# A change to a kernel

A Trainium2 kernel in raw Bass. Each change is traced through the code before it is run; then its result is given, and at the end why.

## The inputs

From the reference program:

~~~python
D_MODEL = 1024
BATCH = 1
SEQ = 512
DEPTH = 2
CHUNK = 64
Q_BLOCK = 128
PLE_DIM = 256
MIX_WIDTH = D_MODEL // 2
POOL_WINDOWS = (2, 4, 8, 16)
POOL_GROUPS = len(POOL_WINDOWS)
POOL_GROUP_DIM = MIX_WIDTH // POOL_GROUPS
CONV_WIDTH = 3
ATTN_HEADS = 4
ATTN_HEAD_DIM = MIX_WIDTH // (2 * ATTN_HEADS)
ATTN_V_DIM = 2 * ATTN_HEAD_DIM
ATTN_QK_WIDTH = ATTN_HEADS * 2 * ATTN_HEAD_DIM
ATTN_V_WIDTH = ATTN_HEADS * ATTN_V_DIM
N_BRANCHES = 3
D_IN = 4 * MIX_WIDTH + 2 * ATTN_QK_WIDTH + ATTN_V_WIDTH + N_BRANCHES * D_MODEL
D_FF = 4 * D_MODEL
EPS = 1e-6
NEG_INF = -1e30
GRID_W = 64
CTX_LEN = 256
N_EVEN = (DEPTH + 1) // 2
N_ODD = DEPTH // 2
N_MOD = 6
D_FF_2 = 4 * D_MODEL
HEAD_DIM = D_MODEL // 16
MLA_HEADS = 8
MLA_NOPE = HEAD_DIM
MLA_ROPE = HEAD_DIM // 2
MLA_V = HEAD_DIM
MLA_Q_LORA = 3 * D_MODEL // 8
MLA_KV_LORA = D_MODEL // 4
GQA_HEADS = 8
GQA_KV_HEADS = 2
GQA_DIM = HEAD_DIM
ATTN_IN = sum(ATTN_PARTS)
MIX_WIDTH_2 = MLA_HEADS * MLA_V + GQA_HEADS * GQA_DIM
def setup_inputs(seed=0):
    out = dict(first_inputs(seed))
    for name, value in second_inputs(seed + 1).items():
        if name != "x":
            out[name + "_2"] = value
    return out
def setup_inputs(seed=0):
    import zlib
    import numpy as np
    out = dict(_drawn_inputs(seed))
    spreads = {}
    factors = {'lam_q1': 4.707,
     'lam_q2': 3.337,
     'norm_ple_g': 3.513,
     'ctx_2': 7.004,
     'norm2_g_2': 8.0,
     'a_q_a_g_2': 8.0,
     'a_w_q_b_2': 5.865,
     'a_kv_a_g_2': 8.0,
     'a_q_norm_g_2': 33.458,
     'a_k_norm_g_2': 32.538,
     'h_f_freq_2': 25.332,
     'final_g_2': 2.736,
     'h_w_in_2': 3.159,
     'h_conv_w_2': 3.365,
     'h_conv_b_2': 8.0,
     'h_f_w1_2': 3.28,
     'h_f_w2_2': 3.31,
     'h_f_b2_2': 3.405,
     'h_f_w3_2': 3.234,
     'h_f_b3_2': 7.055,
     'h_f_w4_2': 3.024,
     'h_skip_2': 8.0,
     'h_w_out_2': 3.19}
    for name, (base, spread) in spreads.items():
        noise = np.random.default_rng([zlib.crc32(name.encode()), seed]).standard_normal(out[name].shape)
        drawn = base * np.exp(spread * noise) if base else spread * noise
        out[name] = jnp.asarray(drawn.astype(out[name].dtype))
    for name, factor in factors.items():
        out[name] = (out[name] * factor).astype(out[name].dtype)
    return out
~~~

## The kernel

This version passes the check below. Parts that the changes do not touch are left out, as marked.

~~~python
import math
from contextlib import ExitStack
import numpy as np
import concourse.bass as bass
from concourse import mybir
F32 = mybir.dt.float32
FR = mybir.dt.float32r
ALU = mybir.AluOpType
ACT = mybir.ActivationFunctionType
AXX = mybir.AxisListType.X
S = 512
D = 1024
# ... lines 13 to 63 left out
def tables():
    t = np.arange(S)
# ... lines 66 to 73 left out
    M = [np.concatenate([np.full((64, S), x), table(f, 8)], 0) for f, x in ((np.cos, 1.0), (np.sin, 0.0))]
    M = [np.concatenate([m, np.zeros((32, S))], 0) for m in M]
    k = np.arange(S) + 0.5
    ang = 2.0 * np.pi * np.outer(t, k) / 1024.0
    w = TWO_PI * t.astype(np.float32) / S
    tn = (t.astype(np.float32) / np.float32(S)).astype(np.float32)
    bands = np.linspace(1e-4, 7, 8, dtype=np.float32)
    fw = (np.float32(TWO_PI) * t.astype(np.float32) / np.float32(S)).astype(np.float32)[:, None] * bands[None]
# ... lines 82 to 87 left out
    out = {"ropeG": np.concatenate(G, 1), "ropeM": np.concatenate(M, 1),
           "C": np.cos(ang), "S": np.sin(ang), "CT": np.cos(ang).T / 512.0, "ST": np.sin(ang).T / 512.0,
           "window": window}
    order = np.concatenate([t[0::2], t[1::2]])
    for n in ("C", "S"):
        out[n] = out[n][order, :256]
    for n in ("CT", "ST"):
        out[n] = out[n][:256, order]
    out["window"] = window[order]
    feats = feats[order]
    out = {k: np.ascontiguousarray(v.astype(np.float32)) for k, v in out.items()}
    f = feats.astype(np.float32)
    fh = (f.view(np.uint32) & np.uint32(0xFFFFF000)).view(np.float32)
    parts = [x.reshape(4, 128, 17).transpose(1, 0, 2).reshape(128, 68) for x in (f, fh, f - fh)]
    out["feats"] = np.concatenate(parts, 1)
    return out
def loads():
    out = []
    def load(tag, done, *pieces, split=True):
        p = max(x[2] for x in pieces)
        n = sum(x[-1] for x in pieces)
        out.append((tag, pieces, p, n, split, done))
    def piece(name, l, r0, kt, c0, nc, p=128):
        return (name, l, p, r0, kt, c0, nc, kt * nc)
    def mlp(M, l, up, down):
# ... lines 113 to 122 stand in the diff
        for j in range(2):
            load(("v", l, j), ("sum", ("v", l, j, 3)), piece("w_in", l, 512 * j, 4, 3072, 512))
        for name, c0 in (("pa", 0), ("cx", 512), ("cc", 1536)):
            for j in range(2):
                load((name, l, j), ("sum", (name, l, 2 * j + 1)), piece("w_in", l, 0, 8, c0 + 256 * j, 256))
        load(("pw", l), ("sum", ("pw", l, 3)), *[piece("pool_w", (l, g), 0, 1, 0, 128) for g in range(4)], split=False)
        for j in range(2):
            load(("cb", l, j), ("sum", ("cb", l, 2 * j + 1)), piece("w_in", l, 0, 8, 1024 + 256 * j, 256))
        for f in range(12):
            br, j = divmod(f, 4)
            load(("g", l, br, j), ("sum", ("g", l, br, 2 * j + 1)), piece("w_in", l, 0, 8, 3584 + 1024 * br + 256 * j, 256))
            if br < 2:
                load(("bo", l, br, j), ("sum", ("bo", l, br, 2 * j + 1)),
                     piece(("w_pool_out", "w_conv_out")[br], l, 0, 4, 256 * j, 256))
        for j in range(4):
            load(("ao", l, j), ("sum", ("ao", l, 2 * j + 1)), piece("w_attn_out", l, 0, 4, 256 * j, 256))
        for j in range(4):
            load(("wo", l, j), ("sum", ("wo", l, 2 * j + 1)), piece("w_o", l, 0, 8, 256 * j, 256))
        mlp(l, l, "w_up", "w_down")
        for j in range(4):
            load(("pg", l, j), ("sum", ("pg", l, 2 * j + 1)), piece("w_ple_gate", l, 0, 8, 256 * j, 256))
            if j % 2 == 0:
                load(("pj", l, j), ("pj_lo", (l, j)), piece("w_ple_proj", l, 0, 2, 256 * j, 512), split=False)
    A, B = "a_w_in_2", "a_w_kv_b_2"
    load(("kv",), ("sum", ("kv", 1, 1)), piece(A, 0, 0, 8, 384, 256))
    load(("gk",), ("sum", ("kr", 1)), *[piece(A, 0, k * 128, 1, a, n) for k in range(8)
                                        for a, n in ((1184, 128), (1184, 64), (640, 32), (1184, 32))])
    load(("gv",), ("sum", ("cq", 2)), *[piece(A, 0, k * 128, 1, a, 128) for k in range(8) for a in (256, 1312)])
    load(("cq",), ("sum", ("cq", 1)), piece(A, 0, 0, 8, 0, 256))
    for j in range(2):
        load(("gq", j), ("sum", ("gq", 2 * j + 1)), piece(A, 0, 0, 8, 672 + 256 * j, 256))
    load(("vm",), ("sum", ("vm", 5)), *[piece(B, 0, 128 * k, 1, 128 * h + 64, 64) for k in range(2) for h in range(8)])
    for h in range(8):
        both = [piece(B, 0, 128 * k, 1, 128 * (h + x), 64) for k in range(2) for x in range(2)]
        load(("hd", h), ("sum", ("hq", h)), piece("a_w_q_b_2", 0, 0, 3, 96 * h, 96), *(both if h % 2 == 0 else ()))
    for j in range(4):
        load(("aw", j), ("sum", ("aw", 2 * j + 1)), piece("a_w_out_2", 0, 0, 8, 256 * j, 256))
    mlp(2, 0, "mlp_w1_2", "mlp_w2_2")
    for j in range(12):
        load(("hw", j), ("sum", ("hw", j, 1)), piece("h_w_in_2", 0, 0, 8, 256 * ((j + 8) % 12), 256))
        if j == 3:
            load(("ct",), ("sum", ("iv", 3, 1, 3)), *[(n, None, 128, 128 * f, 1, 0, 512, 512) for f in range(2) for n in ("CT", "ST")],
                 split="own")
    for j in range(4):
        load(("ho", j), ("sum", ("ho", 2 * j + 1)), piece("h_w_out_2", 0, 0, 8, 256 * j, 256))
# ... lines 168 to 187 left out
    def then_inc(self, sem, key, by=1):
        at = SHARED.get(sem, sem)
        if self.eng is None:
            n = self.book.count[at] = self.book.count.get(at, 0) + by
            assert (sem, key) not in self.book.value, (sem, key)
            assert at == sem or self.book.owner.setdefault(at, self.name) == self.name, (sem, key)
            self.book.value[sem, key] = n
        else:
            self.ins.then_inc(self.sems[at], by)
        self.sig = (sem, key)
        return self
    def wait_ge(self, sem, key):
        if self.eng is None:
            return
        n, at = self.book.value[sem, key], SHARED.get(sem, sem)
        if self.held.get(at, 0) < n:
            self.eng.wait_ge(self.sems[at], n)
            self.held[at] = n
# ... lines 206 to 214 left out
    def activation(self, out, in_, func, **kw):
        return self.put(self.eng and self.eng.activation(out, in_, func, **kw))
    def tensor_tensor(self, out, a, b, op):
        return self.put(self.eng and self.eng.tensor_tensor(out, a, b, op))
# ... lines 219 to 226 left out
    def memset(self, out, value):
        return self.put(self.eng and self.eng.memset(out, value))
# ... lines 229 to 245 left out
def allocate(nc, ctx):
# ... lines 247 to 255 left out
    for name in ("UH", "UL"):
        first = nc.sbuf_tensor(name + "P", [128, 8 * S], F32)
        stream[name + "P"] = first.__enter__()
        first.__exit__(None, None, None)
        stream[name] = sb(name, [128, 8, S], FR)
    FA, FB = twice("FA", "FB", [128, 14336])
    Hs, HB = twice("Hs", "HB", [128, 8, S])
    return dict(
        FA=FA, FB=FB, Hs=Hs, HB=HB, **stream,
        raw=sb("raw", [128, RAWS * RAWN]), wh=sb("wh", [128, PLACES * RAWN], FR),
        wl=sb("wl", [128, PLACES * RAWN], FR),
        RH=sb("RH", [128, 8, S], FR), RL=sb("RL", [128, 8, S], FR),
        SC=sb("SC", [128, 4, 528]), PB=sb("PB", [128, 2304]), PR=sb("PR", [128, NP]),
        CO=sb("CO", [128, sum(CWIDTH)]), ST=sb("ST", [128, 8, 8]), MOD=sb("MOD", [128, 2, 48, 2]),
        RQ=sb("RQ", [128, 36]), MC=sb("MC", [128, 32]), XS=sb("XS", [128, 32]), SH=sb("SH", [128, 8, 2], FR),
        PS=ctx.enter_context(nc.psum_tensor("PS", [128, 8 * 512], F32)))
VM, KG, GV, GQ, KM, QM, PT, TM = 0, 3072, 4608, 5376, 7424, 8960, 9984, 13056
TG = QM
LQ, LK, LV, LM, LG = 0, 2048, 4096, 6144, 10240
SB, JUNK, MB = 1024, 3072, 4096
X1, CS, VV, XX = 0, 4096, 8192, 12288
TAPS, HID, W4S, KS, QR, W4, TAP1, FEAT = 0, 2048, 3072, 8192, 12288, 13312, 14080, 8192
MUL, ADD, SUB, MAX = ALU.mult, ALU.add, ALU.subtract, ALU.max
BLOCKS1 = [(h, q) for h in range(4) for q in range(4)]
FILL_AT = {n: i for i, n in enumerate([n for n in range(16) if n % 4][:11])}
BLOCKS2 = [(h + x, q) for h in range(0, 16, 2) for q in range(4) for x in range(2)]
STEPS = [(0, 0), (0, 1), (1, 0), (1, 1)]
CHUNKS2 = [(s, 2, q, j) for q in range(4) for s in ("up", "dn") for j in range(4)]
SPREAD = (((2, 0), (2, 1)), ((2, 2), (3, 0), (3, 1)), ((3, 2),))
def early_max(i):
    return BLOCKS2[i][0] >= 8 and i % 2 == 0
def rest_made(i):
    return ("b_ev", (i, 1)) if BLOCKS2[i][0] >= 8 and i % 2 else ("b_ed", i)
MODS_AT = [{c: i for i, c in enumerate((3, 4, 5, 6, 7, 12, 13, 14) + tuple(range(15, 31)))}, {1 + i: i for i in range(24)}]
HIDDEN_AT = {1 + 2 * n: n for n in range(3)}
# ... lines 291 to 296 stand in the diff
        "Hs", "UH", "UL", "raw", "wh", "wl", "RH", "RL", "FA", "SC", "PB", "PR", "CO", "ST", "MOD", "MC", "XS", "SH", "PS"))
    FB, HB, RQ, UHP, ULP = bufs["FB"], bufs["HB"], bufs["RQ"], bufs["UHP"], bufs["ULP"]
    wall = aps["wall"]
    book = Book()
    index = {x[0]: i for i, x in enumerate(plan)}
    halves_of = [i for i, x in enumerate(plan) if x[4]]
    ring = [i for i in halves_of if plan[i][4] is True]
    place = {i: s for s, i in enumerate(ring)}
    def before(i):
        return place[i] if i in place else place[next(x for x in ring if x > i)]
    co, o = {}, 0
    for n, w in zip(CONSTS, CWIDTH):
        co[n] = CO[:, o:o + w]
        o += w
    ident, ones = co["ident"], co["ones"]
    def col(name, l, j=0, p=128):
        c = at[(name, l)] + j
        return PR[0:p, c:c + 1]
# ... lines 315 to 320 left out
    def fa(o, n, p=128):
        return FA[0:p, o:o + n]
# ... lines 323 to 336 left out
    def C(k):
# ... lines 338 to 341 left out
    def pair(tag, o, n=128):
        if tag == ("cs",):
            return FB[:, CS + o:CS + o + n], FB[:, CS + 2048 + o:CS + 2048 + o + n]
# ... lines 345 to 358 left out
    def taps(x):
        return FB[:, TAPS + 512 * x:TAPS + 512 * x + 512], FB[:, TAPS + 1024 + 512 * x:TAPS + 1536 + 512 * x]
# ... lines 361 to 371 left out
        return fa(KM, 512) if n in (2, 5) else SSQ
# ... lines 373 to 401 left out
    X_LAST = {1: ("ao", 0, 7), 2: ("up", 0, 3, 7), 3: ("dn", 0, 3, 7), 4: ("ao", 1, 7), 5: ("up", 1, 3, 7),
              6: ("gv", 1), 7: ("gv", 5), 8: ("up", 2, 3, 7), 9: ("iv", 3, 1, 3)}
# ... lines 404 to 414 left out
    FIRST = {0: ("qk", 0, 0), 1: ("up", 0, 0, 0), 3: ("qk", 1, 0), 4: ("up", 1, 0, 0), 7: ("up", 2, 0, 0), 8: ("hw", 0), 9: ("up", 3, 0, 0)}
# ... lines 416 to 425 left out
    def tensor_program(p):
# ... lines 427 to 534 left out
        def filters(c):
            if c in HIDDEN_AT:
                n = HIDDEN_AT[c]
# ... lines 538 to 549 left out
            if c in SPECTRA_AT:
                s, t4 = SPECTRA_AT[c]
                par = t4 // 2
                p.wait_ge("w_lo", ("cs",))
                for f in range(2):
                    for x in range(2):
# ... lines 556 to 558 left out
                        p.wait_ge("f_lo", (s, x, t4))
                        three(ps(key), pair(("cs",), 1024 * x + 256 * t4 + 128 * f), taps(x), t4 % 2 == 0, t4 % 2 == 1)
# ... lines 561 to 570 left out
            if c in TAPS_AT:
                s, t4 = TAPS_AT[c]
                p.wait_ge("hid_lo", 0)
                p.wait_ge("w4", s)
                for d in range(2):
                    key = ("ft", s, t4, d)
                    take(key, ("f_tap", (s, t4, d)))
                    w = FB[:, W4S + 512 * d:W4S + 512 * d + 512]
                    p.matmul(ps(key), FB[:, HID + 128 * t4:HID + 128 * t4 + 128], w, True, False)
                    p.matmul(ps(key), FB[:, HID + 512 + 128 * t4:HID + 640 + 128 * t4], w, False, True).then_inc("sum", key)
        def mlp(M, n):
            for q in range(4):
                for j in range(4):
                    ks, first = (2 * j, 2 * j + 1), q == 0 and j == 0
                    keys = [("up", M, q, k) for k in ks]
                    frees = [[("r_x" if M < 2 or first else "r_sq", (M, q, k))] for k in ks]
                    if first:
                        first_x(("up", M, q, j), keys, frees, n)
                    else:
                        from_x(("up", M, q, j), keys, frees, n, by_tile=n in (7, 9) and q == 0 and j == 1)
                    if M == 2:
                        filters(8 * q + j)
                for j in range(4):
                    tag = ("dn", M, q, j)
                    p.wait_ge("w_lo", tag)
                    for m in range(2):
                        key = ("dn", M, q, 2 * j + m)
# ... lines 598 to 601 left out
        def layer(l):
# ... lines 603 to 679 left out
            def fill(f, head=None):
# ... lines 681 to 702 left out
                for m in range(2):
                    key = ("bo", l, br, 2 * j + m)
                    take(key, ("bo_v", (l, br, 2 * j + m)), of=range(7))
                    part = "ya" if br == 0 else "yb"
                    group(key, ps(key), [(pair(tag, 256 * i + 128 * m), R(4 * br + i), [("part_lo", (part, l, i))]) for i in range(4)])
# ... lines 708 to 766 left out
        def both(tag, key, o, stride=256):
            p.wait_ge("w_lo", tag)
            take(key + (0,), ("a_in", key + (0,)))
            group(key + (0,), ps(key + (0,), NC), [(pair(tag, stride * k + o), C(k), [("c_lo", k)]) for k in range(8)])
# ... lines 771 to 781 left out
        def second_attention():
# ... lines 783 to 788 left out
            def gv(t):
# ... lines 790 to 792 left out
                for k in range(8):
                    if t < 2:
                        h, lo = C(k)
# ... lines 796 to 813 left out
            def latent_query_sums():
# ... lines 815 to 819 left out
                p.then_inc("sum", ("cs",))
# ... lines 821 to 882 left out
            def head(h, part):
                tag = ("hd", h)
                if part == 0:
# ... lines 886 to 890 left out
                elif part == 1:
# ... lines 892 to 900 left out
            for h in range(2):
                for part in range(3):
                    head(h, part)
# ... lines 904 to 915 left out
            def b_scores(*blocks):
# ... lines 917 to 928 left out
                def part(i, o, w):
# ... lines 930 to 936 left out
                if BLOCKS2[blocks[0]][0] < 8:
                    for i in blocks:
                        part(i, 0, 512)
                        part(i, 512, 256)
                else:
                    for o, w in ((0, 512), (512, 256)):
                        for i in blocks:
                            part(i, o, w)
# ... lines 945 to 953 left out
            def b_values(*blocks):
# ... lines 955 to 964 left out
                for k in range(6):
                    for i in blocks:
# ... lines 967 to 970 left out
                        if k == 5:
                            p.then_inc("sum", ("bv", i))
            def built(i):
                h, q = BLOCKS2[i]
                if h < 6 and q < 3:
                    for x, part in SPREAD[q]:
                        head(h + x, part)
# ... lines 978 to 1009 left out
        def hyena():
# ... lines 1011 to 1028 left out
            def spectra(s, f):
                p.wait_ge("w_lo", ("cs",))
                for x in range(2):
                    for par in range(2):
                        key = ("sv", s, f, 2 * x + par)
                        take(key, ("z1", (s, f)), of=high)
                        group(key, ps(key), [(pair(("cs",), 1024 * x + 256 * k + 128 * f), U(k), [("sg_lo", (s, k))])
# ... lines 1036 to 1115 left out
    def scalar_program(a):
        done = [0]
        two = Turns([0, 1])
        def w_hi(tag, ahead=1):
            while done[0] < len(halves_of) and before(halves_of[done[0]]) <= place[index[tag]] + ahead:
                i = halves_of[done[0]]
                t = plan[i][0]
                a.wait_ge("raw%d" % (i % RAWS), t)
                if t == ("cs",):
                    a.wait_ge("sum", ("bv", 63))
                elif t == ("ct",):
                    a.wait_ge("spill", 0)
                    a.wait_ge("u_w", (8, 7))
                elif place[i] >= PLACES:
                    a.wait_ge(*plan[ring[place[i] - PLACES]][5])
                a.activation(pair(t, 0, plan[i][3])[0], whole(t), ACT.Copy).then_inc("w_hi", t)
                done[0] += 1
        def early_hi(n, k):
# ... lines 1134 to 1141 left out
            a.activation(X(n, k)[0], Hs[:, k, :], ACT.Copy, scale=gain(n, k)).then_inc("e_hi", (n, k))
# ... lines 1143 to 1162 left out
        def norm_root(n):
            a.wait_ge("ms", n)
            a.activation(NST, NST, ACT.Sqrt).then_inc("rt", n)
            if n in FIRST:
                w_hi(FIRST[n], 2)
        def norm_hi(n, second=None, shift=None):
            for k in range(8):
                if k == 6 and second:
                    w_hi(second)
                a.wait_ge("u_w", (n, k))
                if n == 6:
                    a.wait_ge("sum", X_LAST[n])
                elif k < 7:
                    a.wait_ge("early", (n, k))
                else:
                    a.wait_ge("sum", {0: ("qk", 0, 3), 3: ("qk", 1, 3), 7: ("up", 2, 0, 1), 8: ("hw", 0, 1), 9: ("up", 3, 0, 1)}[n])
                if shift is None:
                    a.activation(X(n, k)[0], scr(("u", n, k)), ACT.Copy).then_inc("u_hi", (n, k))
                else:
                    a.activation(X(n, k)[0], scr(("u", n, k)), ACT.Identity, bias=shift(k)).then_inc("u_hi", (n, k))
        def silu(l, v):
            a.wait_ge("ld_s", l)
# ... lines 1185 to 1194 stand in the diff
                if n == 2:
                    a.settle()
                    a.activation(FB[:, HID:HID + 512], y, ACT.Copy).then_inc("hid_hi", 0)
            if c in SPECTRA_AT:
                s, t4 = SPECTRA_AT[c]
                if t4 == 1:
                    a.wait_ge("sum", ("fs", s, 1))
                    for f in range(2):
                        if s:
                            a.wait_ge("k_out%d" % f, s - 1)
                        for x in range(2):
                            a.activation(spectrum(f, x)[0], ps(("fs", s, f, x, 0)), ACT.Copy).then_inc("fs_c", (s, f, x))
# ... lines 1207 to 1220 stand in the diff
                a.wait_ge("f_tap", (s, t4, 1))
                if before[0] < 0:
                    a.wait_ge("r_lo", (2, 0, 1))
                else:
                    a.wait_ge("f_ssq", before)
                    a.wait_ge("sum", ("fs",) + before)
                if t4 == 0 and s:
                    a.wait_ge("sum", ("fn", s - 1))
                a.activation(sc(2) if t4 else FQ, fa(QR, 512), ACT.Square)
                a.activation(sc(3), fa(QR + 512, 512), ACT.Square).then_inc("f_sq", (s, t4))
                if t4 == 0:
                    a.wait_ge("f_qr", s)
                for x in range(2):
                    a.activation(taps(x)[0], fa(QR + 512 * x, 512), ACT.Copy).then_inc("f_hi", (s, x, t4))
# ... lines 1235 to 1241 stand in the diff
                            x = scr(("relu", M, q, k))
                            a.activation(x, x, ACT.Square).then_inc("r_sq", (M, q, k))
                            a.settle()
                        else:
                            if q == 0 and j == 0:
                                a.wait_ge("r_x", (M, q, k))
                                a.wait_ge("ws", n)
                                x = scr(("relu", M, q, k))
                                a.activation(x, x, ACT.Relu, bias=ST[:, 5, k:k + 1]).then_inc("r_relu", (M, q, k))
                            else:
                                a.wait_ge("sum", ("up", M, q, k))
                                s = book.place["relu", M, q, k] = two.take(a, ("r_lo", (M, q, k)))
                                x = sc(s)
                                a.activation(x, ps(("up", M, q, k)), ACT.Relu).then_inc("r_relu", (M, q, k))
                            a.wait_ge("r_sq", (M, q, k))
                        if q:
                            a.wait_ge("sum", ("dn", M, q - 1, 7))
                        else:
                            a.wait_ge("sum", (("wo", 0, 7), ("wo", 1, 7), ("aw", 7), ("ho", 7))[M])
                        a.activation(hid(M, k)[0], x, ACT.Copy).then_inc("r_hi", (M, q, k))
                    if M == 2:
                        filters(8 * q + j)
                    if M < 2 and q == 0 and j == 0:
# ... lines 1265 to 1271 stand in the diff
                    if M == 2:
                        filters(8 * q + 4 + j)
        def layer(l):
            n = 3 * l
            w_hi(("qk", l, 0))
            norm_root(n)
            norm_hi(n, ("qk", l, 1))
            hn = Turns([0, 1, 2, 3], ("u_lo", (n, 6)), ("u_lo_g", (n, 7)))
            def head_root(k):
                a.wait_ge("hn_ms", (l, k))
                a.activation(scr(("hn", l, k)), scr(("hn", l, k)), ACT.Sqrt).then_inc("hn_rt", (l, k))
            for k in range(8):
                if k % 2 == 0:
                    w_hi(("qk", l, k // 2))
                a.wait_ge("qk_x", (l, k))
                s = book.place["hn", l, k] = hn.take(a, ("sum", ("hn", l, k)) if k < 4 else ("qk_n", (l, k)))
                a.activation(sc(s), fat(LQ if k < 4 else LK, k % 4), ACT.Square).then_inc("hn_sq", (l, k))
# ... lines 1289 to 1293 left out
            w_hi(("v", l, 0))
            head_root(6)
            head_root(7)
            w_hi(("v", l, 1))
            for t in range(4):
                a.wait_ge("sum", ("v", l, 1, t))
                a.activation(fa(LV + 512 * t, 512), ps(("v", l, t)), ACT.Copy).then_inc("v", (l, t))
            for j in range(2):
                w_hi(("pa", l, j))
                for k in (2 * j, 2 * j + 1):
# ... lines 1304 to 1306 left out
                    a.activation(fat(LM, k), ps(("pa", l, k)), ACT.Copy).then_inc("pa_o", (l, k))
            for j in range(2):
                w_hi(("cx", l, j))
                for k in (2 * j, 2 * j + 1):
                    a.wait_ge("sum", ("cx", l, k))
                    a.activation(fat(LG, k), ps(("cx", l, k)), ACT.Copy).then_inc("cx", (l, k))
            for j in range(2):
                w_hi(("cc", l, j))
            for k in range(4):
# ... lines 1316 to 1318 left out
                a.activation(RH[:, k, :], scr(("ya", l, k)), ACT.Copy).then_inc("part_hi", ("ya", l, k))
# ... lines 1320 to 1338 left out
            def turn(i):
# ... lines 1340 to 1342 left out
                a.activation(sc(s, 16, 16 + nk), ps(("tr", l, i), nk), ACT.Copy).then_inc("p_t", (l, i))
# ... lines 1344 to 1350 left out
            def yc_high(h):
                a.wait_ge("o_n", (l, h))
                a.wait_ge("sum", ("bo", l, 0, 7))
                a.activation(RH[:, h, :], fat(LQ, h), ACT.Copy).then_inc("yc_hi", (l, h))
            def fill(f, head=None):
                br, j = divmod(f, 4)
                w_hi(("g", l, br, j), 1 if head != 3 else 2)
# ... lines 1358 to 1375 left out
                if br < 2:
                    w_hi(("bo", l, br, j))
            exps(0)
            for j in range(2):
                w_hi(("cb", l, j))
                for k in (2 * j, 2 * j + 1):
                    a.wait_ge("part_w", ("yb", l, k))
                    a.activation(RH[:, 4 + k, :], scr(("yb", l, k)), ACT.Copy).then_inc("part_hi", ("yb", l, k))
# ... lines 1384 to 1395 left out
            w_hi(("ao", l, 0), 2)
            for j in range(4):
                for k in (2 * j, 2 * j + 1):
                    if k % 2 and j < 2:
                        w_hi(("ao", l, j + 1), 2)
                    a.wait_ge("mm_w", (l, k))
                    a.wait_ge("sum", ("g", l, 2, 7))
                    a.activation(UH[:, k, :], fat(LM, k), ACT.Copy, scale=0.5).then_inc("mm_hi", (l, k))
            for j in range(4):
                w_hi(("wo", l, j))
                for k in (2 * j, 2 * j + 1):
                    stream(n + 1, k)
            w_hi(("up", l, 0, 0))
            norm_root(n + 1)
            mlp(l, n + 1)
            w_hi(("pg", l, 0))
            norm_root(n + 2)
            for k in range(2):
                a.wait_ge("ld_p", l)
                a.wait_ge("sum", ("dn", l, 3, 7))
                a.activation(proj(512 * k, 512)[0], fa(512 * k, 512), ACT.Copy).then_inc("pp_hi", (l, k))
# ... lines 1417 to 1419 left out
            for j in range(4):
                w_hi(("pg", l, j))
                if j % 2 == 0:
# ... lines 1423 to 1425 left out
                    a.activation(proj(1024, 1024)[0], whole(("pj", l, j)), ACT.Copy).then_inc("pj_hi", (l, j))
# ... lines 1427 to 1439 left out
        def context_hi():
            for k in range(8):
                a.wait_ge("c_w", k)
                a.wait_ge("sum", ("dn", 1, 3, 7))
                a.activation(C(k)[0], fa(PT + NC * k, NC), ACT.Identity, bias=MOD[:, 0, k, 1:2]).then_inc("c_hi", k)
        def evict(key, out, src):
            a.wait_ge("sum", key)
            a.activation(out, src, ACT.Copy).then_inc("a_in", key)
        def second_attention():
# ... lines 1449 to 1463 left out
            def latent_hi(m):
                o, w = ((0, 256), (256, 512))[m]
                for i in range(2):
                    a.wait_ge("kv_w", (m, i))
                    a.activation(pairf(768 * i + o, w)[0], scr(("kvw", m, i), 16, 16 + w), ACT.Copy).then_inc("kv_hi", (m, i))
# ... lines 1469 to 1475 left out
            def cq(m):
                a.wait_ge("sum", ("cq", m))
                a.activation(pairf(1536 + 512 * m, 512)[0], ps(("cq", m)), ACT.Copy, scale=col("a_q_a_g_2", 0, m)).then_inc("cq_hi", m)
                a.activation(query_square(("c", m)), ps(("cq", m)), ACT.Square).then_inc("j_sq", ("c", m))
            def gq(k):
                a.wait_ge("sum", ("gq", k))
                a.activation(fat(GQ, k), ps(("gq", k)), ACT.Copy, scale=col("a_q_norm_g_2", 0)).then_inc("a_in", ("gq", k))
                a.wait_ge("sum", ("rq", 0) if k == 3 else ("cs",))
# ... lines 1484 to 1498 left out
            w_hi(("gv",))
# ... lines 1500 to 1507 left out
            w_hi(("cq",))
# ... lines 1509 to 1514 left out
            w_hi(("gq", 0))
# ... lines 1516 to 1518 left out
            w_hi(("gq", 1))
            for k in range(1, 4):
                gq(k)
            w_hi(("vm",))
# ... lines 1523 to 1527 left out
            def head(h, part):
                if part == 0:
                    w_hi(("hd", h))
                    for i, (o, w) in enumerate(((0, 256), (256, 512)) if h % 2 == 0 else ()):
# ... lines 1532 to 1535 left out
                        for x in range(2):
                            if h == 2 and i == 0:
                                a.activation(keys(h + x, 64, 96), FA[64:96, KM:KM + 768], ACT.Copy)
                            a.activation(keys(h + x, 0, 64)[:, o:o + w], PSh(("hk", h, i), x, w), ACT.Copy).then_inc("hk", (h + x, i))
                elif part == 1:
# ... lines 1541 to 1543 left out
                    a.activation(queries(h), ps(("hq", h), 512, 96), ACT.Copy).then_inc("hq", h)
            for h in range(2):
                for part in range(2):
                    head(h, part)
# ... lines 1548 to 1559 left out
            def b_out(i):
                a.wait_ge("sum", ("bt", i, 0))
                if i >= 4:
                    a.wait_ge("sum", ("bv", i - 4))
                a.activation(fa(PT + 768 * (i % 4), 512), ps(("bt", i, 0)), ACT.Copy).then_inc("b_ev", i)
                if rest_made(i)[0] == "b_ev":
                    a.wait_ge("sum", ("bt", i, 1))
                    a.activation(fa(PT + 768 * (i % 4) + 512, 256), ps(("bt", i, 1), 256), ACT.Copy).then_inc("b_ev", (i, 1))
            def built(i):
                h, q = BLOCKS2[i]
                if h < 6 and q < 3:
                    for x, part in SPREAD[q]:
                        head(h + x, part)
# ... lines 1573 to 1586 left out
            for j in range(4):
                w_hi(("aw", j))
                for k in (2 * j, 2 * j + 1):
                    stream(7, k)
        def om_hi(i):
            h, q = BLOCKS2[i]
            if h % 2 and q == 3:
                a.wait_ge("sum", ("bv", i))
                a.activation(UH[:, h // 2, :], ps(("bo2", h // 2)), ACT.Copy).then_inc("om_hi", h // 2)
        def hyena():
            conv = Turns([0, 1], ("pads", 0))
            def chunk(j, between=None):
                w_hi(("hw", j))
# ... lines 1600 to 1607 left out
            def tile(j, m):
# ... lines 1609 to 1614 left out
                if j:
                    a.wait_ge("sum", key)
                    a.activation(sc(s, 8, 520), ps(key), ACT.Copy)
# ... lines 1618 to 1624 left out
            def signal(s):
                for t4 in range(4):
                    a.wait_ge("sum", ("sg", s, t4))
                    a.wait_ge("sum", ("sv", s - 1, 1, 3) if s else ("dn", 2, 3, 7))
                    a.activation(UH[:, t4, :], ps(("sg", s, t4)), ACT.Copy).then_inc("sg_hi", (s, t4))
            def skip(s):
                od, hf = STEPS[s]
                a.wait_ge("sum", ("sg", s, 3))
                for i in range(4):
                    k = 4 * hf + i
                    a.activation(fat(VV, k), fat(VV, k), ACT.Copy, scale=col("h_skip_2", 0, 8 * od + k)).then_inc("xs", (s, i))
            def butterfly(s, f):
                for x in range(2):
                    a.wait_ge("sum", ("sv", s, f, 2 * x))
                    if (s, f) != (0, 0):
                        a.wait_ge("y_lo_g" if x == 0 else "p_odd", (s - 1 + f, 1 - f, 1))
                    a.activation(T[x], ps(("sv", s, f, 2 * x)), ACT.Copy).then_inc("bf_c", (s, f, x))
            def products(s, f):
                a.wait_ge("sum", ("iv", s - 1 + f, 1 - f, 3) if (s, f) != (0, 0) else ("dn", 2, 3, 7))
                for i, (e, x) in enumerate((("p_even", Z[1]), ("p_even", Z[3]), ("p_odd", Z[0]), ("p_odd", T[0]))):
                    a.wait_ge(e, (s, f, i % 2))
                    a.activation(UH[:, 4 + i, :], x, ACT.Copy).then_inc("y_hi", (s, f, i))
            def mixed(hf):
                for k in range(4 * hf, 4 * hf + 4):
                    a.wait_ge("vx", (2 + hf, k % 4))
                    a.wait_ge("sum", ("hw", 11, 1))
                    a.activation(RH[:, k, :], fat(VV, k), ACT.Copy).then_inc("ym_hi", k)
# ... lines 1652 to 1673 left out
            w_hi(("hw", 9), 2)
# ... lines 1675 to 1678 left out
            w_hi(("ho", 0))
# ... lines 1680 to 1683 left out
            for j in range(4):
                w_hi(("ho", j))
# ... lines 1686 to 1693 left out
        w_hi(("qk", 0, 0), 0)
# ... lines 1695 to 1702 left out
        w_hi(("kv",), 2)
        second_attention()
        w_hi(("up", 2, 0, 0))
        norm_root(7)
        norm_hi(7, ("up", 2, 0, 1), lambda k: MOD[:, 0, 24 + k, 0:1])
        mlp(2, 7)
        w_hi(("hw", 0))
# ... lines 1710 to 1712 left out
        w_hi(("up", 3, 0, 0))
        norm_root(9)
        norm_hi(9, ("up", 3, 0, 1), lambda k: MOD[:, 1, 24 + k, 0:1])
        mlp(3, 9)
        norm_root(10)
    def vector_program(v):
        done = [0]
        pairs = Turns([2, 3])
        def w_lo(tag, ahead=1):
            while done[0] < len(halves_of) and before(halves_of[done[0]]) <= place[index[tag]] + ahead:
                i = halves_of[done[0]]
                t = plan[i][0]
                h, lo = pair(t, 0, plan[i][3])
                v.wait_ge("w_hi", t)
                v.tensor_tensor(lo, whole(t), h.bitcast(F32), SUB).then_inc("w_lo", t)
                done[0] += 1
# ... lines 1729 to 1801 left out
                if l == 0:
                    v.tensor_tensor(MOD[:, 0, 0:16, 1], MOD[:, 0, 0:16, 1], PR[:, c:c + 16], ADD)
                v.tensor_tensor(MOD[:, l, :, 0], MOD[:, l, :, 0], PR[:, c:c + 48], ADD).then_inc("modb", l)
        def phase(n):
            K1, K2, K3 = 6.28125, 0.0019340515136718750, 1.2555261113698463e-06
            MAGIC = 12582912.0
            r = 128 if n == 2 else 64
            y, kk = (PB[0:r, 512:1024] if n % 2 == 0 else PB[0:r, 0:512]), PB[0:r, 1024:1536]
            v.wait_ge("sum", ("hid", n))
            v.tensor_scalar(y, ps(("hid", n), 512, r), col("h_f_b%d_2" % (n + 1), 0, 0, r), col("h_f_freq_2", 0, n, r),
                            ADD, MUL).then_inc("hid_y", n)
            v.settle()
            v.tensor_scalar(kk, y, 1.0 / TWO_PI, MAGIC, MUL, ADD)
            v.settle()
            v.tensor_scalar(kk, kk, MAGIC, None, SUB)
            for kc in (K1, K2, K3):
                v.settle()
                v.stt(y, kk, -kc, y, MUL, ADD)
# ... lines 1820 to 1832 stand in the diff
                for f in range(2):
                    for x in range(2):
                        (ka, kb), odd = spectrum(f, x), ps(("fs", s, f, x, 1))
                        v.wait_ge("fs_c", (s, f, x))
                        v.tensor_tensor(kb, *((ka, odd) if x == 0 else (odd, ka)), SUB)
                        v.settle()
                        v.tensor_tensor(ka, ka, odd, ADD).then_inc("fs_k", (s, f, x))
                v.wait_ge("sum", ("fn", s))
# ... lines 1841 to 1862 stand in the diff
                if t4:
                    v.wait_ge("f_lo", (s, 1, t4 - 1))
                for d in range(2):
                    v.wait_ge("sum", ("ft", s, t4, d))
                    v.tensor_tensor(qr[d], ps(("ft", s, t4, d)), window(s, t4), MUL).then_inc("f_tap", (s, t4, d))
                if t4 == 0:
                    v.wait_ge("f_sq", (s, 0))
                    x, y = FA[0:1, QR:QR + 512], FA[0:1, QR + 512:QR + 1024]
                    v.tensor_tensor(x, x, y, ADD)
                    v.settle()
                    v.tensor_scalar(x, x, 0.5, None, MUL).then_inc("f_qr", s)
        def mlp(M, n):
# ... lines 1875 to 1881 stand in the diff
                            v.wait_ge("sum", ("up", M, q, k))
                            if M < 2:
                                v.wait_ge("rs", n)
                                v.stt(sc(s), ps(("up", M, q, k)), 0.0, rstd(n), MAX, MUL).then_inc("r_x", (M, q, k))
                            else:
                                v.tensor_tensor(sc(s), ps(("up", M, q, k)), rstd(n), MUL).then_inc("r_x", (M, q, k))
                        x = scr(("relu", M, q, k))
                        if M >= 2:
                            v.wait_ge("r_relu", (M, q, k))
                            y = x if q == 0 and j == 0 else ps(("up", M, q, k))
                            v.tensor_tensor(x, y, x, MUL).then_inc("r_sq", (M, q, k))
                        v.wait_ge("r_hi", (M, q, k))
                        h, lo = hid(M, k)
                        v.tensor_tensor(lo, x, h.bitcast(F32), SUB).then_inc("r_lo", (M, q, k))
                    if M == 2:
                        filters(8 * q + j)
                    if M < 2 and q == 0 and j == 0:
                        for x in range(2 - M):
                            v.wait_ge("sig", (M, x))
                            w = fa(SB + 1024 * x, 1024)
                            v.tensor_tensor(w, w, fa(JUNK, 1024), MUL).then_inc("silu", (M, x))
                    c = 8 * q + j
                    if M < 2 and c in MODS_AT[M]:
                        modulation(M, MODS_AT[M][c])
# ... lines 1906 to 1912 stand in the diff
                            v.wait_ge("h_dn", (M, q - 1, k))
                        add_h("h_dn", (M, q, k), ps(("dn", M, q, k)), k, gate(k) if gate else None)
                        if q == 3 and k and M < 3:
                            early_low(n + 1, k - 1)
                    if M == 2:
                        filters(8 * q + 4 + j)
                    c = 8 * q + 4 + j
                    if M < 2 and c in MODS_AT[M]:
                        modulation(M, MODS_AT[M][c])
            if M < 3:
                early_low(n + 1, 7)
        def layer(l):
            n = 3 * l
            nlam, subg = lam[l]
            w_lo(("qk", l, 0))
            norm(n)
            if l == 0:
# ... lines 1930 to 2132 left out
            w_lo(("up", l, 0, 0))
# ... lines 2134 to 2182 left out
        def context_low():
            for k in range(8):
                h, lo = C(k)
                v.wait_ge("c_hi", k)
                v.stt(lo, fa(PT + NC * k, NC), MOD[:, 0, k, 1:2], h.bitcast(F32), ADD, SUB).then_inc("c_lo", k)
        def second_attention():
# ... lines 2189 to 2227 left out
            def query_roots():
                v.wait_ge("sum", ("cs",))
# ... lines 2230 to 2277 left out
            def head(h, part):
                if part == 0:
                    w_lo(("hd", h))
                if part == 2:
                    rope(("h", h), queries(h), 96, "M")
            for h in range(2):
                for part in range(3):
                    head(h, part)
# ... lines 2286 to 2307 left out
            def out(i):
# ... lines 2309 to 2311 left out
                if i >= 4:
                    v.wait_ge("sum", ("bv", i - 4))
# ... lines 2314 to 2319 left out
            def built(i):
                h, q = BLOCKS2[i]
                if h < 6 and q < 3:
                    for x, part in SPREAD[q]:
                        head(h + x, part)
# ... lines 2325 to 2347 left out
        def hyena():
# ... lines 2349 to 2373 left out
            def products(s, f):
                even0, odd0, even1, odd1 = (ps(("sv", s, f, i)) for i in range(4))
                k0, k1, k2, k3 = (fat(XX, i) for i in range(4))
                before = (s - 1 + f, 1 - f)
                for x in range(2):
                    even, odd = ps(("sv", s, f, 2 * x)), ps(("sv", s, f, 2 * x + 1))
                    v.wait_ge("bf_c", (s, f, x))
                    v.wait_ge("sum", ("sv", s, f, 2 * x + 1))
# ... lines 2382 to 2485 left out
        w_lo(("up", 2, 0, 0))
# ... lines 2487 to 2493 left out
        w_lo(("up", 3, 0, 0))
# ... lines 2495 to 2502 left out
    def gpsimd_program(g):
# ... lines 2504 to 2560 left out
        def filters(s, t4):
            for x in range(2):
                h, lo = taps(x)
                g.wait_ge("f_hi", (s, x, t4))
                g.tensor_tensor(lo, fa(QR + 512 * x, 512), h.bitcast(F32), SUB).then_inc("f_lo", (s, x, t4))
# ... lines 2566 to 2599 left out
    def sync_program(s):
        where = {}
        for M in range(2):
            for c, i in MODS_AT[M].items():
                q, j = divmod(c + 1, 8)
                where[("up", M, q, j) if j < 4 else ("dn", M, q, j - 4)] = (M, i)
# ... lines 2606 to 2629 left out
        def filter_loads(c):
# ... lines 2631 to 2633 left out
            if c in WEIGHTS_AT:
                i = WEIGHTS_AT[c]
                if i:
                    s.wait_ge("w4_s", i - 1)
                else:
                    s.wait_ge("sum", ("hid", 0))
                s.dma_start(fa(W4, 1024), aps["w4"][i]).then_inc("ld_w4", i, 16)
# ... lines 2641 to 2649 left out
            if c - 9 in WEIGHTS_AT:
                i = WEIGHTS_AT[c - 9]
# ... lines 2652 to 2654 left out
        def spectrum_load(i, f):
            if (i, f) != (0, 0):
                s.wait_ge("m_t", (i - 1 + f, 1 - f))
            else:
                s.wait_ge("f_lo", (3, 1, 3))
                s.wait_ge("w4_s", 3)
            s.wait_ge("k_out%d" % f, i)
            s.dma_start(fa(XX, 2048), aps["kspec"][2 * i + f]).then_inc("k_in", (i, f), 16)
        for r, x in enumerate(plan):
# ... lines 2664 to 2669 left out
            if tag == ("dn", 1, 3, 3):
# ... lines 2671 to 2684 left out
            if tag == ("ho", 3):
                s.wait_ge("sum", ("iv", 3, 1, 3))
                for i, (k, n) in enumerate(((0, 2), (2, 6))):
                    s.dma_start(Hs[:, k:k + n, :].rearrange("p a b -> p (a b)"), aps["spill"][:, S * k:S * (k + n)]).then_inc(
# ... lines 2689 to 2716 left out
def kernel(**inputs):
# ... lines 2718 to 2739 left out
    cs = constants()
    arrays["consts"] = _np.ascontiguousarray(_np.concatenate([cs[n] for n in CONSTS], 1))
# ... lines 2742 to 2750 left out
    w4 = x["h_f_w4_2"][0].reshape(64, 2, 2, 2, 512).transpose(2, 3, 0, 1, 4).reshape(4, 64, 1024)
    arrays["w4"] = _np.ascontiguousarray(_np.concatenate([w4, w4], 1))
# ... lines 2753 to 2778 left out
    aps["out"] = nc.dram_tensor("outT", [D, S], _mybir.dt.float32, kind="ExternalOutput").ap()
    aps["spill"] = nc.dram_tensor("spill", [128, 8 * S], _mybir.dt.float32).ap()
# ... lines 2781 to 2787 left out
~~~

## The check

Each version is built for the chip and then run in the instruction-level simulator with its race detector on. The run must end, and the outputs must be finite and agree with the reference within bounds. A version can fail by a data race, a semaphore race, a deadlock, NaN or inf, wrong values, a read of memory that it has not written, or a refusal by the build. The simulator fills memory that was never written with NaN and refuses most reads of bytes that still belong to an earlier tile.

## Change 1, to the kernel above

~~~diff
--- before.py
+++ after.py
@@ -113,10 +113,10 @@
         for q in range(4):
             for j in range(4):
                 load(("up", M, q, j), ("sum", ("up", M, q, 2 * j + 1)), piece(up, l, 0, 8, 1024 * q + 256 * j, 256))
-                if M == 2 and q == 0 and j == 1:
-                    load(("cs",), ("sum", ("sv", 3, 1, 3)), *[piece(n, None, 0, 4, 0, 256) for n in ("C", "S")], split="own")
             for j in range(4):
                 load(("dn", M, q, j), ("sum", ("dn", M, q, 2 * j + 1)), piece(down, l, 1024 * q, 8, 256 * j, 256))
+                if M == 2 and q == 0 and j == 0:
+                    load(("cs",), ("sum", ("sv", 3, 1, 3)), *[piece(n, None, 0, 4, 0, 256) for n in ("C", "S")], split="own")
     for l in range(2):
         for i, c0 in enumerate((2048, 2304, 2560, 2816)):
             load(("qk", l, i), ("sum", ("qk", l, 2 * i + 1)), piece("w_in", l, 0, 8, c0, 256))
@@ -291,6 +291,8 @@
 TAPS_AT = {6 + 5 * s + t4: (s, t4) for s in range(4) for t4 in range(4)}
 SPECTRA_AT = {7 + 5 * s + t4: (s, t4) for s in range(4) for t4 in range(4)}
 WEIGHTS_AT = {5 + 5 * s: s for s in range(4)}
+def halves_ahead(part, M, q, j):
+    return 2 if (part, M, q, j) in (("up", 3, 0, 1), ("up", 2, 0, 2), ("dn", 1, 3, 1)) else 1
 def build(nc, aps, bufs, ctx, plan, offset):
     at, _ = param_columns()
     Hs, UH, UL, raw, wh, wl, RH, RL, FA, SC, PB, PR, CO, ST, MOD, MC, XS, SH, PS = (bufs[n] for n in (
@@ -1185,10 +1187,19 @@
             if v:
                 a.wait_ge("silu", (l, 0))
             a.activation(fa(JUNK, 1024), fa(SB + 1024 * v, 1024), ACT.Sigmoid).then_inc("sig", (l, v))
+        def tap_weights(s):
+            a.wait_ge("w4_s", s)
+            if s:
+                a.wait_ge("sum", ("ft", s - 1, 3, 1))
+            for d in range(2):
+                a.activation(FB[:, W4S + 512 * d:W4S + 512 * d + 512], fa(QR + 512 * d, 512), ACT.Copy)
+            a.then_inc("w4_h", s)
         def filters(c):
             if c in HIDDEN_AT:
                 n = HIDDEN_AT[c]
                 w_hi(("up" if c < 4 else "dn", 2, 0, c % 4), 2)
+                if n == 2:
+                    tap_weights(0)
                 a.wait_ge("hid_r", n)
                 y = PB[0:128 if n == 2 else 64, 512:1024] if n % 2 == 0 else PB[0:64, 0:512]
                 a.activation(y, y, ACT.Sin).then_inc("hid", n)
@@ -1207,14 +1218,8 @@
                 if t4 == 3:
                     a.wait_ge("ms", ("fn", s))
                     a.activation(root(s), root(s), ACT.Sqrt).then_inc("rt", ("fn", s))
-            if c in WEIGHTS_AT:
-                s = WEIGHTS_AT[c]
-                a.wait_ge("w4_s", s)
-                if s:
-                    a.wait_ge("sum", ("ft", s - 1, 3, 1))
-                for d in range(2):
-                    a.activation(FB[:, W4S + 512 * d:W4S + 512 * d + 512], fa(QR + 512 * d, 512), ACT.Copy)
-                a.then_inc("w4_h", s)
+            if c in WEIGHTS_AT and WEIGHTS_AT[c]:
+                tap_weights(WEIGHTS_AT[c])
             if c in TAPS_AT:
                 s, t4 = TAPS_AT[c]
                 before = (s, t4 - 1) if t4 else (s - 1, 3)
@@ -1235,7 +1240,7 @@
         def mlp(M, n):
             for q in range(4):
                 for j in range(4):
-                    w_hi(("up", M, q, j))
+                    w_hi(("up", M, q, j), halves_ahead("up", M, q, j))
                     for k in (2 * j, 2 * j + 1):
                         if M < 2:
                             a.wait_ge("r_x", (M, q, k))
@@ -1265,7 +1270,7 @@
                         for v in range(2 - M):
                             silu(M, v)
                 for j in range(4):
-                    w_hi(("dn", M, q, j))
+                    w_hi(("dn", M, q, j), halves_ahead("dn", M, q, j))
                     if q == 3:
                         for k in (2 * j, 2 * j + 1):
                             stream(n + 1, k)
@@ -1820,13 +1825,31 @@
             v.settle()
             v.tensor_scalar(y, y, 3.1415925, -3.1415925, ALU.min, MAX).then_inc("hid_r", n)
             if n == 2:
+                v.memset(FB[64:128, HID + 512:HID + 1024].bitcast(F32), 0.0)
                 v.wait_ge("hid_hi", 0)
-                v.memset(FB[64:128, HID + 512:HID + 1024].bitcast(F32), 0.0)
                 v.tensor_tensor(FB[0:64, HID + 512:HID + 1024], y[0:64], FB[0:64, HID:HID + 512].bitcast(F32), SUB).then_inc("hid_lo", 0)
         def filters(c):
+            qr = [fa(QR + 512 * d, 512) for d in range(2)]
+            if c in WEIGHTS_AT:
+                s = WEIGHTS_AT[c]
+                v.wait_ge("ld_w4", s)
+                if s:
+                    v.wait_ge("f_lo", (s - 1, 1, 3))
+                else:
+                    v.wait_ge("sum", ("bv", 63))
+                w = fa(W4, 1024)
+                v.tensor_tensor(qr[0], w[:, 0:512], w[:, 512:1024], ADD)
+                v.tensor_tensor(qr[1], w[:, 0:512], w[:, 512:1024], SUB).then_inc("w4_s", s)
             if c in HIDDEN_AT:
                 w_lo(("up" if c < 4 else "dn", 2, 0, c % 4), 2)
                 phase(HIDDEN_AT[c])
+            if c in WEIGHTS_AT:
+                s = WEIGHTS_AT[c]
+                v.wait_ge("w4_h", s)
+                for d in range(2):
+                    x = FB[64:128, W4S + 512 * d:W4S + 512 * d + 512]
+                    v.tensor_tensor(x, qr[d][64:128], x.bitcast(F32), SUB)
+                v.then_inc("w4", s)
             if c in SPECTRA_AT and SPECTRA_AT[c][1] == 3:
                 s = SPECTRA_AT[c][0]
                 v.wait_ge("sum", ("fs", s, 3))
@@ -1841,22 +1864,6 @@
                 v.tensor_scalar(root(s), ps(("fn", s), 4), 0.5, EPS, MUL, ADD).then_inc("ms", ("fn", s))
                 v.wait_ge("rt", ("fn", s))
                 v.reciprocal(root(s), root(s)).then_inc("rs", ("fn", s))
-            qr = [fa(QR + 512 * d, 512) for d in range(2)]
-            if c in WEIGHTS_AT:
-                s = WEIGHTS_AT[c]
-                v.wait_ge("ld_w4", s)
-                if s:
-                    v.wait_ge("f_lo", (s - 1, 1, 3))
-                else:
-                    v.wait_ge("sum", ("bv", 63))
-                w = fa(W4, 1024)
-                v.tensor_tensor(qr[0], w[:, 0:512], w[:, 512:1024], ADD)
-                v.tensor_tensor(qr[1], w[:, 0:512], w[:, 512:1024], SUB).then_inc("w4_s", s)
-                v.wait_ge("w4_h", s)
-                for d in range(2):
-                    x = FB[64:128, W4S + 512 * d:W4S + 512 * d + 512]
-                    v.tensor_tensor(x, qr[d][64:128], x.bitcast(F32), SUB)
-                v.then_inc("w4", s)
             if c in TAPS_AT:
                 s, t4 = TAPS_AT[c]
                 v.wait_ge("win%d" % (t4 % 2), (s, t4))
@@ -1875,7 +1882,7 @@
             gate = gate_of(M)
             for q in range(4):
                 for j in range(4):
-                    w_lo(("up", M, q, j))
+                    w_lo(("up", M, q, j), halves_ahead("up", M, q, j))
                     for k in (2 * j, 2 * j + 1):
                         if M < 2 or (q == 0 and j == 0):
                             s = book.place["relu", M, q, k] = pairs.take(v, ("r_lo", (M, q, k)))
@@ -1906,7 +1913,7 @@
                 if M == 2 and q == 3:
                     gains(8)
                 for j in range(4):
-                    w_lo(("dn", M, q, j))
+                    w_lo(("dn", M, q, j), halves_ahead("dn", M, q, j))
                     for k in (2 * j, 2 * j + 1):
                         v.wait_ge("sum", ("dn", M, q, k))
                         if q:
~~~

### Trace

1. Hunks in order.
- `loads`: the `("cs",)` load (4096 columns in FB at `CS`) moves from after `("up",2,0,1)` to after `("dn",2,0,0)`.
- New `halves_ahead`: 2 for `("up",3,0,1)`, `("up",2,0,2)`, `("dn",1,3,1)`, else 1.
- Scalar `filters`: the weights copy becomes `tap_weights(s)`. For s = 0 it runs in the n == 2 hidden block, before the `hid_r` wait. For s = 1..3 it keeps its place after the spectra block.
- Scalar `mlp`: both `w_hi` calls pass `halves_ahead`.
- Vector `phase(2)`: the memset of `FB[64:128, HID+512:HID+1024]` moves ahead of the `hid_hi` wait.
- Vector `filters`: the add and subtract into QR (`w4_s`) move to the top. The `w4_h` wait and low halves (`w4`) come after the hidden block and before the spectra block.
- Vector `mlp`: both `w_lo` calls pass `halves_ahead`.

2. The `cs` move. It is `split="own"`, so it is outside `ring`, and `before` gives the place of the next ring entry, now `("dn",2,0,1)`. At c = 3 both engines call the halves routine with tag `("up",2,0,3)` and ahead 2, which reaches `("dn",2,0,1)` and so includes `cs`. The scalar side waits `("bv",63)` before writing. The first printed reader is in the spectra block at c = 7, behind `w_lo` of `("cs",)`. The conversion precedes the read, so nothing is read unwritten.

3. `halves_ahead`. Scalar and vector use the same value for each tag. The scalar side still waits `plan[ring[place[i] - PLACES]][5]` before overwriting a place. The value of `PLACES` is left out, so whether two ahead can wait on a sum not yet reachable cannot be counted here. The same distance is used at c = 1, 3 and 5 by the hidden blocks, and by `norm_root`.

4. The moved memset. The bytes are columns 2560..3071, rows 64 to 127. VM covers columns 0..3071 if FA and FB share storage (`twice` is left out). Does anything now order the attention reads before the memset? At c = 5 the vector engine runs the s = 0 weights part first, with `v.wait_ge("sum", ("bv", 63))`, and only then `phase(2)`. That wait precedes the memset in the same stream. The subtraction that follows writes rows 0 to 63, which are disjoint, and still waits `hid_hi`. That closes the region.

5. c = 5, s = 0, traced on both engines.
- Vector: waits `ld_w4` 0 and `bv` 63, writes QR, increments `w4_s` 0. Then `w_lo`, then `phase(2)` up to `hid_r` 2, then waits `hid_hi` 0, writes `hid_lo`, waits `w4_h` 0.
- Scalar: `w_hi` first, then waits `w4_s` 0, copies to W4S, increments `w4_h` 0. Then waits `hid_r` 2, applies the sine and writes `hid_hi` 0.
- `w4_s` is issued before the vector engine waits on anything the scalar engine does in this call, and `w_hi` precedes `tap_weights(0)`. No circle. The low-half subtraction reads `qr[d][64:128]` and `FB[64:128, ...]`, both SBUF starting at partition 64, and the `w4_h` wait orders it.

6. c = 10. `WEIGHTS_AT` has 5, 10, 15, 20. `SPECTRA_AT = 7 + 5*s + t4` gives c = 10 → (0, 3). `TAPS_AT` covers 6..9 and 11..14, so c = 10 has spectra (0, 3) and weights 1 together. `filters(10)` is called on both engines from `filters(8 * q + j)` with q = 1, j = 2.

7. Vector at c = 10, in new order.
- Waits `ld_w4` 1, then `f_lo` (0,1,3); writes QR; increments `w4_s` 1.
- No hidden block.
- `v.wait_ge("w4_h", s)` with s = 1.
- Low halves, `w4` 1.
- Only then the spectra block, which issues `v.tensor_scalar(root(s), ...).then_inc("ms", ("fn", s))` with s = 0.

8. Scalar at c = 10. The spectra block comes first. With t4 == 3 it runs `a.wait_ge("ms", ("fn", s))` for s = 0, then the square root and `rt`. Only afterwards comes `if c in WEIGHTS_AT and WEIGHTS_AT[c]: tap_weights(WEIGHTS_AT[c])`, whose `a.then_inc("w4_h", s)` yields `w4_h` 1.

9. Do these form a circle? The vector engine waits `w4_h` 1 before it issues `ms` `("fn",0)`. The scalar engine waits `ms` `("fn",0)` before it issues `w4_h` 1. Each engine has one in-order stream, so neither can pass its wait. Before the change the vector engine ran the spectra block first, so `ms` preceded the `w4_h` wait and matched the scalar order.

10. Could either wait be dropped? `wait_ge` skips only when `held` already has the count. That would need an earlier wait on a count reached by the same or a later increment, and that wait would itself be stuck. `SHARED` semaphores count in the order of one owner's program, so sharing gives no early release. The `ms` key `("fn", 0)` can be registered only once, by the assertion in `then_inc`, and that is the printed vector line. Both waits remain.

11. Remaining places. c = 15 pairs spectra (1, 3) with weights 2, and c = 20 pairs (2, 3) with weights 3. Both would repeat the circle, but c = 10 is never passed. QR reuse at c = 10 is behind `f_lo` (0,1,3), so no race comes earlier there.

12. Weighing. The c = 5 reordering and the memset close by their waits, and the ahead distances cannot be faulted from the printed lines. The mutual wait at c = 10 is independent of timing and certain on every schedule. The forecast is a hang in the third MLP, with scalar on `ms` and vector on `w4_h`.

Verdict before the run: it deadlocks (chance of passing: 2 in 100).

### Result

The version deadlocked.

~~~text
DeadlockException: Deadlock detected!
simulate(): machine quiescent with 16 timeline(s) still parked — deadlock:
  Core 0: ACT waits for DVE, DVE waits for ACT.
  Core 0: ACT is stuck at I-19032 (Activation, kernel.py:216): s_means 
~~~

## Trying a fix

Steps 7 to 9 found the circle. At c = 10, ACT waits `ms` ("fn", 0) before its square root, likely the `s_means` Activation at I-19032 through `kernel.py:216`, while DVE waits `w4_h` 1 before issuing that `ms`. The message ends after `s_means`; its 16 timelines name no key.

~~~diff
--- before.py
+++ after.py
@@ -1844,11 +1844,4 @@
                 w_lo(("up" if c < 4 else "dn", 2, 0, c % 4), 2)
                 phase(HIDDEN_AT[c])
-            if c in WEIGHTS_AT:
-                s = WEIGHTS_AT[c]
-                v.wait_ge("w4_h", s)
-                for d in range(2):
-                    x = FB[64:128, W4S + 512 * d:W4S + 512 * d + 512]
-                    v.tensor_tensor(x, qr[d][64:128], x.bitcast(F32), SUB)
-                v.then_inc("w4", s)
             if c in SPECTRA_AT and SPECTRA_AT[c][1] == 3:
                 s = SPECTRA_AT[c][0]
@@ -1865,4 +1858,11 @@
                 v.wait_ge("rt", ("fn", s))
                 v.reciprocal(root(s), root(s)).then_inc("rs", ("fn", s))
+            if c in WEIGHTS_AT:
+                s = WEIGHTS_AT[c]
+                v.wait_ge("w4_h", s)
+                for d in range(2):
+                    x = FB[64:128, W4S + 512 * d:W4S + 512 * d + 512]
+                    v.tensor_tensor(x, qr[d][64:128], x.bitcast(F32), SUB)
+                v.then_inc("w4", s)
             if c in TAPS_AT:
                 s, t4 = TAPS_AT[c]
~~~

At c = 10, 15 and 20 the vector engine now issues `ms` before it waits `w4_h`, matching the scalar order. At c = 5 no spectra block runs, so the intended early weights order stays. QR is still written early, behind `f_lo` of the previous step, and nothing in the spectra block touches it. The remaining risk is a fault hidden behind c = 10: the left-out load order, or the ahead distance at ("up", 3, 0, 1). That risk looks small. Chance of passing: 88 in 100.

The patched version passed the check.

The run confirms that issuing `ms` ahead of the `w4_h` wait removes the circle; the patched version was not run on a chip. The patch cures the fault, covers c = 15 and c = 20 too, and gives up only the low halves' place above the spectra block. That nothing in that block touches QR rested on the left-out body of `spectrum`. The change's other hunks were not tested alone.

## Why change 1 failed

Each engine issues its program in order, so where each of two engines waits for an increment of the other, at least one of them must issue what the other needs before its own wait. Before the change both ran the spectra block first and handed over the weights afterwards, which kept the two orders compatible.

The rule comes from the code's own order of waits and increments. The Trainium skill's page on debugging hangs lists an unsatisfiable set of semaphore waits as a cause of kernel hangs, so a chip would hang too (not run).

The trace in hindsight. The forecast before the change was run was right. Steps 7 to 9 decided it and hold. Recounted, 7 + 5*0 + 3 = 10 and 5 + 5*1 = 10; c = 15 and 20 coincide likewise, as step 11 says.

Step 3 rested on the left-out value of `PLACES`, and step 4 on the left-out `twice`. The `cs` move, the wider `halves_ahead` and the earlier memset stand unchanged in the patched version, which passed, so together they hold in the simulator. The `SHARED` table is not printed, but step 10's remark rests on the printed owner assertion in `then_inc`, and the deadlock agrees that neither wait was released.

To carry over. When a handshake between two engines is moved within a per-step routine, list for every step index which blocks coincide, and check that both engines still meet their mutual waits and increments in a compatible order, not only at the index the move was made for.
